# A change to a kernel

A Trainium2 kernel in Tile for eight cores. Each change is traced through the code before it is run; then its result is given, and at the end why.

## The inputs

From the reference program:

~~~python
D_MODEL = 2048
BATCH = 1
SEQ = 256
DEPTH = 1
HEAD_DIM = 128
A_HEADS = 8
DIL_PATTERNS = ((128, 1), (512, 4), (2048, 16))
B_Q_HEADS = 8
B_KV_HEADS = 2
GRID_W = 64
ROPE_THETA = 10000.0
Q_BLOCK = 128
NORM_EPS = 1e-6
PEER_HEADS = 8
PEER_N_KEYS = 128
PEER_N_EXPERTS = PEER_N_KEYS * PEER_N_KEYS
PEER_QUERY_DIM = 256
PEER_TOPK = 16
TOKEN_BLOCK = 128
A_WIDTH = A_HEADS * HEAD_DIM
B_Q_WIDTH = B_Q_HEADS * HEAD_DIM
B_KV_WIDTH = B_KV_HEADS * HEAD_DIM
MIX_WIDTH = A_WIDTH + B_Q_WIDTH
IN_COLS = 3 * A_WIDTH + B_Q_WIDTH + 2 * B_KV_WIDTH
kernel_name = "hybrid_dilated_gqa_peer_encoder"
_drawn_inputs = setup_float32
def setup_float32(seed: int = 0) -> dict:
    key = jax.random.key(0)
    ks = jax.random.split(key, 12)
    f32 = jnp.float32
    x = jax.random.normal(ks[0], (BATCH, SEQ, D_MODEL), f32)
    norm1_g = 1.0 + 0.02 * jax.random.normal(ks[1], (DEPTH, D_MODEL), f32)
    w_in = jax.random.normal(ks[2], (DEPTH, D_MODEL, IN_COLS), f32) * D_MODEL ** -0.5
    q_norm_g = 1.0 + 0.02 * jax.random.normal(ks[3], (DEPTH, HEAD_DIM), f32)
    k_norm_g = 1.0 + 0.02 * jax.random.normal(ks[4], (DEPTH, HEAD_DIM), f32)
    w_out = jax.random.normal(ks[5], (DEPTH, MIX_WIDTH, D_MODEL), f32) * MIX_WIDTH ** -0.5
    norm2_g = 1.0 + 0.02 * jax.random.normal(ks[6], (DEPTH, D_MODEL), f32)
    peer_w_query = jax.random.normal(ks[7], (DEPTH, D_MODEL, PEER_HEADS * PEER_QUERY_DIM), f32) * D_MODEL ** -0.5
    peer_sub_keys = jax.random.normal(ks[8], (DEPTH, PEER_HEADS, 2, PEER_N_KEYS, PEER_QUERY_DIM // 2), f32) * (PEER_QUERY_DIM // 2) ** -0.5
    peer_u = jax.random.normal(ks[9], (DEPTH, PEER_N_EXPERTS, D_MODEL), f32) * D_MODEL ** -0.5
    peer_v = jax.random.normal(ks[10], (DEPTH, PEER_N_EXPERTS, D_MODEL), f32) * PEER_HEADS ** -0.5
    final_norm_g = 1.0 + 0.02 * jax.random.normal(ks[11], (D_MODEL,), f32)
    return {"x": x, "norm1_g": norm1_g, "w_in": w_in, "q_norm_g": q_norm_g,
            "k_norm_g": k_norm_g, "w_out": w_out, "norm2_g": norm2_g,
            "peer_w_query": peer_w_query, "peer_sub_keys": peer_sub_keys,
            "peer_u": peer_u, "peer_v": peer_v, "final_norm_g": final_norm_g}
def setup_float32(seed=0):
    import zlib
    import numpy as np
    out = dict(_drawn_inputs(seed))
    spreads = {}
    factors = {'norm1_g': 3.409,
     'q_norm_g': 7.441,
     'k_norm_g': 8.0,
     'final_norm_g': 8.462,
     'norm2_g': 7.006}
    for name, (base, spread) in spreads.items():
        noise = np.random.default_rng([zlib.crc32(name.encode()), seed]).standard_normal(out[name].shape)
        drawn = base * np.exp(spread * noise) if base else spread * noise
        out[name] = __import__('jax').numpy.asarray(drawn.astype(out[name].dtype))
    for name, factor in factors.items():
        out[name] = (out[name] * factor).astype(out[name].dtype)
    return out
def setup_inputs():
    return {k: jnp.asarray(v).astype(jnp.bfloat16) for k, v in setup_float32(0).items()}
~~~

## The kernel

This version passes the check below. Parts that the changes do not touch are left out, as marked.

~~~python
import math
import ml_dtypes
import numpy as np
import concourse.bass as bass
from concourse import mybir
BF = mybir.dt.bfloat16
F32 = mybir.dt.float32
I32 = mybir.dt.int32
U32 = mybir.dt.uint32
FR = mybir.dt.float32r
A = mybir.AluOpType
AF = mybir.ActivationFunctionType
AX = mybir.AxisListType
G = [list(range(8))]
KB = 1024
EPS = 1e-6
SC = 128 ** -0.5
def input_shard_spec():
    return {
        "peer_u": (None, ("core_a", "core_b", "hbm"), None),
        "peer_v": (None, ("core_a", "core_b", "hbm"), None),
    }
def _consts():
    i = np.arange(128)
    ident = np.eye(128)
    iota = np.tile(i[None, :], (128, 1))
# ... lines 27 to 47 left out
    codes = np.tile(np.array(codes, dtype=np.int32)[None, :], (128, 1))
    return cb, rope, np.ascontiguousarray(bias), np.ascontiguousarray(codes)
SEG = ((0, 1, 16), (1, 2, 8), (2, 4, 5), (4, 8, 3), (8, 16, 1))
MAN = {mybir.EngineType.PE, mybir.EngineType.DVE, mybir.EngineType.Activation}
NC = sum((b - a) * n for a, b, n in SEG)
def exchange(tc, out, in_, stream=None, **kw):
    with tc.collective(replica_groups=G, shared_outs=[out], sems=1, stream=stream) as cc:
        (r,) = cc.sems
        n = cc.remote_dma_broadcast_einops(out, in_, remote_sem=r, **kw)
        cc.wait_inc(r, n, acquire=[out])
def kernel(tc, ins, outs):
# ... lines 59 to 66 left out
    with tc.sbuf_pool(name="big", bufs=1) as big, tc.sbuf_pool(name="sm", bufs=1) as sm, tc.psum_pool(name="ps", bufs=8) as pp:
        def ps(shape=(128, 512), dt=F32):
            return pp.tile(list(shape), dt, name="ps", tag="ps")
        def at(kb, shape, dt, name):
            return big.tile(list(shape), dt, name=name, offset=int(kb * KB))
        def st(shape, dt, name):
            return sm.tile(list(shape), dt, name=name)
        UT = [at(4 * i, [128, 8, 128, 2], BF, f"ut{i}") for i in range(16)]
        xt = [at(128 + 4 * t, [128, 2048], BF, f"x{t}") for t in range(2)]
        xhi = at(136, [128, 16, 256], BF, "xhi")
        xf = at(112, [128, 16, 256], FR, "xf")
        wkq = at(100, [128, 16, 192], FR, "wkq")
        wkf = at(92, [128, 16, 128], FR, "wkf")
        wqf = at(84, [128, 16, 128], FR, "wqf")
        wkv = at(62, [128, 16, 64], BF, "wkv")
        wqb = at(58, [128, 16, 128], BF, "wqb")
        wka = at(54, [128, 16, 128], BF, "wka")
        wqa = at(50, [128, 16, 128], BF, "wqa")
        wva = at(46, [128, 16, 128], BF, "wva")
        rope = at(44, [128, 2, 2, 128], F32, "rope")
        gq = at(37, [128, 128], BF, "gq")
        gk = at(37.25, [128, 128], BF, "gk")
        tq = at(40, [128, 2, 2, 128], F32, "tq")
        tk = at(38, [128, 2, 2, 128], F32, "tk")
        kvs = at(37.5, [128, 2, 64], F32, "kvs")
        kvr = at(33, [128, 8, 2, 64], F32, "kvr")
# ... lines 93 to 100 left out
        g1n = st([16, 128], BF, "g1n")
        g2c = st([128, 2], BF, "g2c")
        codes = st([128, NC], I32, "codes")
        def dep(x, y, sync=True):
            c = mybir.DependencyClass.Sync if sync else mybir.DependencyClass.NoSync
            tc.add_manual_dep(x.ins, y.ins.name, mybir.DependencyInfo(c, mybir.DependencyReason.DATA), reason="order")
        cbv = cb_d[:].rearrange("p (a b) -> p a b", a=7)
        nc.scalar.dma_start(out=cb[:, 0:1], in_=cbv[:, 0:1])
        nc.scalar.dma_start(out=g1n[:], in_=ins["norm1_g"][0].rearrange("(k p) -> k p", p=128))
        wi = ins["w_in"][0].rearrange("(k p) c -> p k c", p=128)
        kvc = 4096 + (pid // 4) * 128 + ((pid % 4) // 2) * 256 + (pid % 2) * 64
        for h in range(2):
            for t in range(2):
                nc.sync.dma_start(out=xt[t][:, 1024 * h:1024 * h + 1024], in_=ins["x"][0, 128 * t:128 * t + 128, 1024 * h:1024 * h + 1024])
            for k in range(2 * h, 2 * h + 2):
                nc.sync.dma_start(out=wkv[:, 4 * k:4 * k + 4], in_=wi[:, 4 * k:4 * k + 4, bass.ds(kvc, 64)])
        def load_w(w, c0):
            for h in range(4):
                nc.sync.dma_start(out=w[:, 4 * h:4 * h + 4], in_=wi[:, 4 * h:4 * h + 4, bass.ds(pid * 128 + c0, 128)])
        load_w(wqb, 3072)
        load_w(wka, 1024)
        nc.sync.dma_start(out=rope[:], in_=rope_d[:].rearrange("p (a b c) -> p a b c", a=2, b=2))
        nc.sync.dma_start(out=gq[:], in_=ins["q_norm_g"][0].partition_broadcast(128))
        nc.sync.dma_start(out=gk[:], in_=ins["k_norm_g"][0].partition_broadcast(128))
        nc.sync.dma_start(out=g2c[:], in_=ins["norm2_g"][0, bass.ds(pid * 256, 256)].rearrange("(m j) -> m j", j=2))
        load_w(wqa, 0)
        def load_late(g1_, g2_):
            def go(d, g):
                dep(d, g)
            go(nc.sync.dma_start(out=bias[:], in_=bias_d[bass.ds(pid, 1)].rearrange("a p (h c) -> (a p) h c", h=2)), g1_)
            for h in range(4):
                go(nc.sync.dma_start(out=wva[:, 4 * h:4 * h + 4], in_=wi[:, 4 * h:4 * h + 4, bass.ds(pid * 128 + 2048, 128)]), g1_)
            wov = ins["w_out"][0].rearrange("(a R p) c -> p a R c", a=2, R=8)
            for a in (0, 1):
                for h in range(2):
                    go(nc.sync.dma_start(out=wo[:, a, 4 * h:4 * h + 4], in_=wov[:, a, 4 * h:4 * h + 4, bass.ds(pid * 256, 256)]), g1_)
        def load_wq(qs, g):
            wqv = ins["peer_w_query"][0].rearrange("(R q i j) c -> R q i j c", R=8, q=8, i=16)
            for q in qs:
                d = nc.sync.dma_start(out=wq[:, q], in_=wqv[:, q, :, :, bass.ds(pid * 256, 256)])
                if g is not None:
                    dep(d, g)
        def load_skn(g):
            dep(nc.sync.dma_start(out=skn[:], in_=ins["peer_sub_keys"][0, bass.ds(pid, 1)].rearrange("a c n d -> n (a c) d")), g)
        def load_cb(g):
            dep(nc.sync.dma_start(out=cb[:, 1:7], in_=cbv[:, 1:7]), g)
            dep(nc.sync.dma_start(out=codes[:], in_=codes_d[:]), g)
        def load_u(i, gate=None):
            u = at(64 + 4 * i, [128, 4, 512], BF, f"u{i}")
            ul = ins["peer_u"][0, 128 * i:128 * i + 128].rearrange("(c el) (a f) -> el a c f", el=32, a=4)
            for a in range(4):
                d = nc.sync.dma_start(out=u[32 * a:32 * a + 32], in_=ul[:, a])
                if gate is not None:
                    dep(d, gate)
            return u
        def trans_u(i, u):
            uu = u[:].rearrange("p c f -> p (c f)").bitcast(U32).rearrange("p (c b q i) -> p q c b i", c=4, b=2, q=8)
            nc.vector.transpose(out=UT[i][:].rearrange("p q e j -> p (q e j)").bitcast(U32).rearrange("p (q c e) -> p q c e", q=8, c=4), in_=uu)
        us = []
        idb = cb[:, 0]
        idf = st([128, 128], F32, "idf")
        ones = st([128, 128], F32, "ones")
        onb = st([128, 1], BF, "onb")
        nhalf = st([128, 4], F32, "nhalf")
        wz = at(16, [128, 512], BF, "wz")
        with tc.manual_schedule(engines=MAN):
            nc.vector.memset(nhalf[:], -0.5)
            nc.vector.memset(wz[:], 0.0)
            nc.vector.memset(ones[:], 1.0)
            nc.vector.memset(onb[:], 1.0)
            nc.vector.tensor_copy(out=idf[:], in_=idb)
        wzs = st([128, 128], BF, "wzs")
        nc.gpsimd.memset(wzs[:], 0.0)
        def warm(n, src=None):
            p = ps()
            for _ in range(n):
                if src is None:
                    nc.tensor.matmul(p[:], lhsT=wz[:, 0:128], rhs=wz[:], start=True, stop=True)
                else:
                    nc.tensor.matmul(p[:, 0:256], lhsT=wzs[:], rhs=src, start=True, stop=True)
        def rstd_of(ms, name, w=2, eps=True):
            if eps:
                m = st([ms.shape[0], w], F32, name + "m")
                nc.gpsimd.tensor_scalar(out=m[:], in0=ms, scalar1=EPS, scalar2=None, op0=A.add)
                ms = m[:]
            r = st([ms.shape[0], w], F32, name)
            nc.gpsimd.tensor_tensor(out=r[:], in0=ms, in1=nhalf[0:ms.shape[0], 0:w], op=A.pow)
            return r
        def diag(col, name):
            dg = at(24, [128, 2, 128], F32, name + "d") if name == "r1b" else st([128, 2, 128], F32, name + "d")
            for t in range(2):
                nc.vector.tensor_scalar(out=dg[:, t], in0=idf[:], scalar1=col[:, t:t + 1], scalar2=None, op0=A.mult)
            return dg
        def rowcast(col, name, dg):
            p = ps()
            nc.tensor.matmul(p[:, 0:256], lhsT=ones[:], rhs=dg[:].rearrange("p t n -> p (t n)"), start=True, stop=True)
            r = at(42, [128, 256], F32, name) if name == "r1b" else st([128, 256], F32, name)
            nc.scalar.copy(out=r[:], in_=p[:, 0:256])
            return r
        ss1 = st([128, 2], F32, "ss1")
# ... lines 201 to 204 left out
        pkq = [ps(), ps()]
        def conv(dst, src, h):
            nc.vector.tensor_copy(out=dst[:, 4 * h:4 * h + 4], in_=src[:, 4 * h:4 * h + 4])
        with tc.manual_schedule(engines=MAN):
            nc.scalar.activation(out=dm[:], in_=nhalf[:], func=AF.Exp)
            warm(7)
            g1p = ps((128, 16), BF)
            nc.tensor.transpose(g1p[:], g1n[:], idb[0:16, 0:16])
            nc.vector.tensor_copy(out=g1[:], in_=g1p[:])
            for kk in range(8):
                p = [ps((128, 2, 128), BF), ps((128, 2, 128), BF)]
                for k in range(2):
                    for t in range(2):
                        c = (2 * kk + k) * 128
                        nc.tensor.transpose(p[k][:, t], xt[t][:, c:c + 128], idb)
                for k in range(2):
                    kc = 2 * kk + k
                    src = p[k][:].rearrange("p t n -> p (t n)")
                    if k and kk not in (2, 5):
                        nc.vector.tensor_scalar(out=xf[:, kc], in0=src, scalar1=g1[:, kc:kc + 1], scalar2=None, op0=A.mult)
                    else:
                        nc.scalar.activation(out=xf[:, kc], in_=src, func=AF.Copy, scale=g1[:, kc:kc + 1])
                if kk == 3:
                    warm(2)
            for h in range(4):
                nc.gpsimd.tensor_copy(out=wkq[:, 4 * h:4 * h + 4, 0:64], in_=wkv[:, 4 * h:4 * h + 4])
            warm(6)
            for h in range(4):
                conv(wkq[:, :, 64:192], wqb, h)
                for k in range(4 * h, 4 * h + 4):
                    for t in range(2):
                        nc.tensor.matmul(pkq[t][:, 0:192], lhsT=xf[:, k, 128 * t:128 * t + 128], rhs=wkq[:, k], start=k == 0, stop=k == 15)
            for t in range(2):
                nc.scalar.activation(out=(sqj if t else sqk)[:], in_=xt[t][:], func=AF.Square, scale=2048 ** -0.5, accum_out=ss1[:, t:t + 1])
            for t in range(2):
                gkv = nc.scalar.copy(out=kvs[:, t], in_=pkq[t][:, 0:64])
            r1 = rstd_of(ss1[:], "r1")
        for t in range(2):
            nc.gpsimd.tensor_copy(out=xs[:, t], in_=xt[t][:, bass.ds(pid * 256, 256)])
        load_late(gkv, None)
        load_wq(range(4), None)
        exchange(tc, kvr[:], kvs[:], stream="kv", repeat="R p a f -> S p R a f")
        for tab, g in ((tq, gq), (tk, gk)):
            nc.gpsimd.tensor_tensor(out=tab[:, 0], in0=rope[:, 0], in1=g[:].unsqueeze(1).to_broadcast([128, 2, 128]), op=A.mult)
            for e in range(2):
                nc.gpsimd.tensor_tensor(out=tab[:, 1, :, e::2], in0=rope[:, 1, :, e::2], in1=g[:, 1 - e::2].unsqueeze(1).to_broadcast([128, 2, 64]), op=A.mult)
        g2f = st([128, 2], F32, "g2f")
        nc.gpsimd.tensor_copy(out=g2f[:], in_=g2c[:])
        def hd_pass(p, w, k0=0, k1=16):
            for k in range(k0, k1):
                nc.tensor.matmul(p[:, 0:256], lhsT=w[:, k], rhs=xf[:, k], start=k == 0, stop=k == 15)
        sqs = st([128, 128], BF, "sqs")
        qkT = [None, None]
        def rope_norm(i, tab):
            ropd = at(18 + i, [128, 2, 128], F32, f"ropd{i}")
            rop2 = at(16 + i, [128, 2, 128], F32, f"rop2{i}")
            ssq = st([128, 2], F32, f"ssq{i}")
            for t in range(2):
                nc.scalar.activation(out=sqs[:], in_=qkB[:, i, t], func=AF.Square, scale=128 ** -0.5, accum_out=ssq[:, t:t + 1])
            for e in range(2):
                nc.vector.tensor_tensor(out=rop2[:, :, e::2], in0=qkB[:, i, :, 1 - e::2], in1=tab[:, 1, :, e::2], op=A.mult)
            nc.vector.tensor_tensor(out=ropd[:], in0=qkB[:, i], in1=tab[:, 0], op=A.mult)
            nc.vector.tensor_tensor(out=ropd[:], in0=ropd[:], in1=rop2[:], op=A.add)
            rn = rstd_of(ssq[:], f"rn{i}")
            return ropd, rn
        def rope_fin(i, ropd, rn):
            for t in range(2):
                nc.vector.tensor_scalar(out=ropd[:, t], in0=ropd[:, t], scalar1=rn[:, t:t + 1], scalar2=SC if i == 0 else None, op0=A.mult, **({"op1": A.mult} if i == 0 else {}))
        def rope_tr(i, ropd, p=None):
            p = p or ps()
            for t in range(2):
                nc.tensor.transpose(p[:, 128 * t:128 * t + 128], ropd[:, t], idf[:])
            qt = at(22 + i, [128, 256], FR, f"bT{i}")
            nc.scalar.copy(out=qt[:], in_=p[:, 0:256])
            qkT[i] = qt
        mixr = []
        mo_src = []
        b4 = (pid // 4) * 4
        vb = st([128, 2, 128], BF, "vb")
        kaT = at(28, [128, 256], FR, "kaT")
        qaT = at(32, [128, 256], FR, "qaT")
        va = st([128, 2, 128], BF, "va")
        with tc.manual_schedule(engines=MAN):
            pka = ps()
            for h in range(4):
                conv(wkf, wka, h)
                hd_pass(pka, wkf, 4 * h, 4 * h + 4)
            for t in range(2):
                nc.vector.tensor_scalar(out=qkB[:, 0, t], in0=pkq[t][:, 64:192], scalar1=r1[:, t:t + 1], scalar2=None, op0=A.mult)
            dg1 = diag(r1, "r1b")
            pqa = ps()
            conv(wqf, wqa, 0)
            rdq = rope_norm(0, tq)
            r1b = rowcast(r1, "r1b", dg1)
            hd_pass(pqa, wqf, 0, 4)
            conv(wqf, wqa, 1)
            hd_pass(pqa, wqf, 4, 8)
            rope_fin(0, *rdq)
            nc.scalar.copy(out=xhi[:, 0:4], in_=xf[:, 0:4])
            nc.scalar.copy(out=xhi[:, 4:8], in_=xf[:, 4:8])
            nc.vector.scalar_tensor_tensor(out=kaT[:], in0=pka[:, 0:256], scalar=SC, in1=r1b[:], op0=A.mult, op1=A.mult)
            rope_tr(0, rdq[0])
            for h in range(2, 4):
                conv(wqf, wqa, h)
                hd_pass(pqa, wqf, 4 * h, 4 * h + 4)
            for t in range(2):
                nc.vector.tensor_scalar(out=qkB[:, 1, t].rearrange("p (s f) -> p s f", s=2), in0=kvr[:, bass.ds(b4, 2), t], scalar1=r1[:, t:t + 1], scalar2=None, op0=A.mult)
            rdk = rope_norm(1, tk)
            nc.scalar.copy(out=xhi[:, 8:12], in_=xf[:, 8:12])
            for t in range(2):
                nc.scalar.activation(out=vb[:, t].rearrange("p (s f) -> p s f", s=2), in_=kvr[:, bass.ds(b4 + 2, 2), t], func=AF.Copy, scale=r1[:, t:t + 1])
            sA = [ps(), ps()]
            sB = [ps(), ps()]
            pk1 = ps()
            pva = [ps(), ps()]
            def va_pass(h):
                for t in range(2):
                    for k in range(4 * h, 4 * h + 4):
                        nc.tensor.matmul(pva[t][:, 0:128], lhsT=xhi[:, k, 128 * t:128 * t + 128], rhs=wva[:, k], start=k == 0, stop=k == 15)
            for t in range(2):
                for h in range(2):
                    nc.tensor.matmul(sA[t][:, 0:256], lhsT=idb, rhs=bias[:, h, 128 - 128 * t:384 - 128 * t], start=h == 0, stop=False)
            mx = st([128, 2, 2], F32, "mx")
            smx = st([128, 2, 2], F32, "smx")
            rc = st([128, 2, 2], F32, "rc")
            pe = [[at(58 + a + 0.5 * t, [128, 256], BF, f"pe{a}{t}") for t in range(2)] for a in range(2)]
            def smax(a, sc_):
                for t in range(2):
                    nc.vector.tensor_reduce(out=mx[:, a, t:t + 1], in_=sc_[t][:, 0:256], axis=AX.X, op=A.max, negate=True)
            def sexp(a, sc_):
                for t in range(2):
                    nc.scalar.activation(out=pe[a][t][:], in_=sc_[t][:, 0:256], func=AF.Exp, bias=mx[:, a, t:t + 1], scale=1.0, accum_out=smx[:, a, t:t + 1])
            def soft2(a, ts=(0, 1)):
                for t in ts:
                    nc.vector.reciprocal(out=rc[:, a, t:t + 1], in_=smx[:, a, t:t + 1])
                    nc.vector.tensor_scalar(out=pe[a][t][:], in0=pe[a][t][:], scalar1=rc[:, a, t:t + 1], scalar2=None, op0=A.mult)
            def ptr(a, t):
                p = ps((128, 2, 128), BF)
                for kt in range(2):
                    nc.tensor.transpose(p[:, kt], pe[a][t][:, 128 * kt:128 * kt + 128], idb)
                pT = at(60 + a + 0.5 * t, [128, 2, 128], BF, f"pT{a}{t}")
                (nc.scalar.copy if a else nc.vector.tensor_copy)(out=pT[:], in_=p[:])
                return pT
            mr = [[None, None], [None, None]]
            def pv(a, t, pT, v):
                o = ps()
                for kt in range(2):
                    nc.tensor.matmul(o[:, 0:128], lhsT=v[:, kt], rhs=pT[:, kt], start=kt == 0, stop=kt == 1)
                mo = st([128, 128], BF, f"mo{a}{t}")
                g = (nc.vector.tensor_copy if t or a else nc.scalar.copy)(out=mo[:], in_=o[:, 0:128])
                mr[a][t] = at(128 + 4 * a + 2 * t, [128, 8, 128], BF, f"mr{a}{t}")
                exchange(tc, mr[a][t][:], mo[:], stream=f"m{a}{t}", repeat="R p t -> S p R t")
                return g
            nc.vector.tensor_tensor(out=qaT[:], in0=pqa[:, 0:256], in1=r1b[:], op=A.mult)
            for t in range(2):
                nc.tensor.matmul(sA[t][:, 0:256], lhsT=qaT[:, 128 * t:128 * t + 128], rhs=kaT[:], start=False, stop=True)
            smax(0, sA)
            sexp(0, sA)
            nc.scalar.copy(out=xhi[:, 12:16], in_=xf[:, 12:16])
            rope_fin(1, *rdk)
            va_pass(0)
            rope_tr(1, rdk[0], pk1)
            va_pass(1)
            for t in range(2):
                nc.tensor.matmul(sB[t][:, 0:256], lhsT=qkT[0][:, 128 * t:128 * t + 128], rhs=qkT[1][:], start=True, stop=True)
            soft2(0)
            smax(1, sB)
            sexp(1, sB)
            pTA = [ptr(0, 0), ptr(0, 1)]
            va_pass(2)
            soft2(1)
            pT10 = ptr(1, 0)
            pT11 = ptr(1, 1)
            pv(1, 0, pT10, vb)
            gate0 = pv(1, 1, pT11, vb)
            va_pass(3)
            nc.scalar.activation(out=va[:, 0], in_=pva[0][:, 0:128], func=AF.Copy, scale=r1[:, 0:1])
            nc.vector.tensor_scalar(out=va[:, 1], in0=pva[1][:, 0:128], scalar1=r1[:, 1:2], scalar2=None, op0=A.mult)
            pv(0, 0, pTA[0], va)
            gate1 = pv(0, 1, pTA[1], va)
        load_wq(range(4, 8), gate0)
        load_skn(gate0)
        us += [load_u(0, gate1)]
        iotai = st([128, 128], I32, "iotai")
        nc.gpsimd.iota(iotai[:], pattern=[[1, 128]], base=0, channel_multiplier=0)
        msk = st([128, 3], I32, "msk")
        for c, v in enumerate((-128, -256, 127)):
            nc.gpsimd.iota(msk[:, c:c + 1], pattern=[[0, 1]], base=v, channel_multiplier=0)
        m15 = st([128, 2], I32, "m15")
        for c, v in enumerate((240, 15)):
            nc.gpsimd.iota(m15[:, c:c + 1], pattern=[[0, 1]], base=v, channel_multiplier=0)
        iok = st([128, 2, 16, 16], BF, "iok")
        for c, v in enumerate((16, 1)):
            nc.gpsimd.iota(iok[:, c], pattern=[[v, 16], [0, 16]], base=0, channel_multiplier=0, allow_small_or_imprecise_dtypes=True)
        fgb = at(176, [128, 256], BF, "fgb")
        x1b = st([128, 2, 256], BF, "x1b")
        x1q = at(60, [128, 2, 256], BF, "x1q")
        hT = at(144, [128, 16, 256], BF, "hT")
        ohA = at(128, [128, 4, 128, 8], BF, "ohA")
        ohB = at(152, [128, 4, 128, 8], BF, "ohB")
        io8 = at(52, [128, 128, 8], BF, "io8")
        dep(nc.gpsimd.iota(io8[:], pattern=[[1, 128], [0, 8]], base=0, channel_multiplier=0, allow_small_or_imprecise_dtypes=True), gate1)
        gr_ = [at(136 + 4 * h, [128, 8, 16, 16], BF, f"grr{h}") for h in range(2)]
        gsth = [at(160 + 4 * h, [128, 8, 16, 16], BF, f"gst{h}") for h in range(2)]
        hh = [at(28 + 4 * h, [128, 16, 128], BF, f"hh{h}") for h in range(2)]
        V = [None] * 16
        def trans(i):
            trans_u(i, us[i])
        x1s = at(177, [128, 8, 2, 256], BF, "x1s")
        NRAW = 4
        def mm(i, p, q0, q1):
            for q in range(q0, q1):
                for j in range(2):
                    if i >= NRAW:
                        nc.tensor.matmul(p[:, 0:256], lhsT=UT[i][:, q, :, j], rhs=x1s[:, q, j], start=(q == 0 and j == 0), stop=(q == 7 and j == 1))
                        continue
                    for t in range(2):
                        nc.tensor.matmul(p[:, 128 * t:128 * t + 128], lhsT=UT[i][:, q, :, j], rhs=x1t[t][j][:, q], start=(q == 0 and j == 0 and t == 0), stop=(q == 7 and j == 1), skip_group_check=True)
        def evac(i, p, r2b):
            if i < NRAW:
                nc.scalar.activation(out=hT[:, i], in_=act[:, i], func=AF.Gelu_apprx_tanh)
            else:
                nc.scalar.activation(out=hT[:, i], in_=p[:, 0:256], func=AF.Gelu_apprx_tanh)
        def chunk(i, r2b):
            p = ps()
            mm(i, p, 0, 8)
            evac(i, p, r2b)
        with tc.manual_schedule(engines=MAN):
            px = [[ps(), ps()], [ps(), ps()]]
            wos = wo[:].rearrange("p a R (m j) -> p a R j m", j=2)
            xsv = xs[:].rearrange("p t (m j) -> p t j m", j=2)
            for t in range(2):
                for j in range(2):
                    nc.tensor.matmul(px[t][j][:, 0:128], lhsT=xsv[:, t, j], rhs=idb, start=True, stop=False)
                    for R in range(8):
                        nc.tensor.matmul(px[t][j][:, 0:128], lhsT=wos[:, 1, R, j], rhs=mr[1][t][:, R], start=False, stop=False)
            x1gs = [st([128, 2, 128], BF, f"x1g{t}") for t in range(2)]
            for t in range(2):
                for j in range(2):
                    for R in range(8):
                        nc.tensor.matmul(px[t][j][:, 0:128], lhsT=wos[:, 0, R, j], rhs=mr[0][t][:, R], start=False, stop=R == 7)
                    if j == 0:
                        nc.vector.tensor_scalar(out=x1gs[t][:, 0], in0=px[t][0][:, 0:128], scalar1=g2f[:, 0:1], scalar2=None, op0=A.mult)
                    else:
                        gate = nc.scalar.activation(out=x1gs[t][:, 1], in_=px[t][1][:, 0:128], func=AF.Copy, scale=g2f[:, 1:2])
                    exchange(tc, x1t[t][j][:], x1gs[t][:, j], stream=f"x1{t}{j}", repeat="R (x i) t -> S (R i) x t", sizes=dict(i=16))
                for j in range(2):
                    nc.scalar.activation(out=x1q[:, j, 128 * t:128 * t + 128], in_=px[t][j][:, 0:128], func=AF.Square, scale=2048 ** -0.5)
            us += [load_u(1, gate), load_u(2, gate)]
            p = ps()
            for t in range(2):
                for j in range(2):
                    nc.tensor.matmul(p[:, t:t + 1], lhsT=x1q[:, j, 128 * t:128 * t + 128], rhs=onb[:], start=j == 0, stop=j == 1)
            ss2p = st([128, 2], F32, "ss2p")
            gate = nc.vector.tensor_scalar(out=ss2p[:], in0=p[:, 0:2], scalar1=EPS / 8, scalar2=None, op0=A.add)
            ss2r = st([128, 8, 2], F32, "ss2r")
            exchange(tc, ss2r[:], ss2p[:], stream="ss", repeat="R p t -> S p R t")
            trans(0)
            for t in range(2):
                for j in range(2):
                    nc.scalar.copy(out=x1b[:, j, 128 * t:128 * t + 128], in_=px[t][j][:, 0:128])
            x1r = st([128, 8, 2, 32], BF, "x1r")
            exchange(tc, x1r[:], x1b[:], stream="xr", rearrange="R m j (S t) -> S m R j t")
# ... lines 468 to 471 left out
            nc.vector.tensor_reduce(out=ss2[:], in_=ss2r[:].rearrange("p R t -> p t R"), axis=AX.X, op=A.add)
            r2 = rstd_of(ss2[:], "r2", 2, False)
            qTb = at(132, [128, 2, 256], BF, "qTb")
            pq = [ps(), ps()]
            def query(t, j):
                sl = slice(128 * t, 128 * t + 128)
                for c in range(2):
                    for q in range(8):
                        nc.tensor.matmul(pq[c][:, sl], lhsT=wq[:, q, j, 128 * c:128 * c + 128], rhs=x1t[t][j][:, q], start=(q == 0 and j == 0), stop=(q == 7 and j == 1))
                    if t == 1 and j == 1:
                        nc.scalar.copy(out=qTb[:, c], in_=pq[c][:, 0:256])
            query(0, 0)
            query(0, 1)
# ... lines 485 to 487 left out
            for c in range(2):
                nc.tensor.transpose(skp[:, c], skn[:, c], idb)
            nc.scalar.copy(out=skT[:], in_=skp[:])
            query(1, 1)
            dg2 = diag(r2, "r2b")
            trans(1)
            r2b = rowcast(r2, "r2b", dg2)
            pc = [ps() for _ in range(4)]
            mm(0, pc[0], 0, 2)
            p = ps()
            for t in range(2):
                for c in range(2):
                    nc.tensor.matmul(p[:, 256 * t + 128 * c:256 * t + 128 * c + 128], lhsT=qTb[:, c, 128 * t:128 * t + 128], rhs=skT[:, c], start=True, stop=True)
            sci = at(128, [128, 4, 128], I32, "sc")
            sc = sci[:].bitcast(F32)
            nc.vector.scalar_tensor_tensor(out=sci[:], in0=p[:].bitcast(I32).rearrange("p (a n) -> p a n", a=4), scalar=msk[:, 0:1], in1=iotai[:].unsqueeze(1).to_broadcast([128, 4, 128]), op0=A.bitwise_and, op1=A.bitwise_or)
            mm(0, pc[0], 2, 8)
            for q in range(0, 8, 4):
                for j in range(2):
                    for t in range(2):
                        nc.gpsimd.tensor_tensor(out=x1s[:, q:q + 4, j, 128 * t:128 * t + 128], in0=x1t[t][j][:, q:q + 4], in1=r2b[:, 128 * t:128 * t + 128].unsqueeze(1).to_broadcast([128, 4, 128]), op=A.mult)
            mm(1, pc[1], 0, 8)
            top = st([128, 2, 2, 16], F32, "top")
# ... lines 511 to 521 left out
            for i in range(4):
                nc.scalar.copy(out=act[:, i], in_=pc[i][:, 0:256])
                nc.gpsimd.tensor_tensor(out=act[:, i], in0=act[:, i], in1=r2b[:], op=A.mult)
            x1c = st([128, 2, 32, 8], BF, "x1c")
            for j in range(2):
                nc.gpsimd.tensor_copy(out=x1c[:, j], in_=x1r[:, :, j].rearrange("p c t -> p t c"))
            for t, c in tc4:
                nc.vector.max(out=top[:, t, c, 8:16], in_=scr[:, 2 * t + c])
# ... lines 530 to 533 left out
            for c in range(2):
                nc.scalar.copy(out=idr[:, c], in_=idxi[:, :, c].unsqueeze(3).to_broadcast([128, 2, 16, 16]))
            cand = st([128, 2, NC], F32, "cand")
            o = 0
# ... lines 538 to 549 left out
            nbm = st([128, 2], F32, "nbm")
            nc.vector.scalar_tensor_tensor(out=nbm[:], in0=best[:, :, 0], scalar=-1.0, in1=r2[:], op0=A.mult, op1=A.mult)
            for t in range(2):
                nc.vector.match_replace(out=scr[:, t, 0:NC], in_to_replace=best[:, t, 0:8], in_values=cand[:, t], imm_value=-3e38)
# ... lines 554 to 556 left out
            ge = st([128, 2, 16], F32, "ge")
            nc.scalar.activation(out=gz[:, 0:1], in_=nhalf[:, 0:1], func=AF.Exp)
            for t in range(2):
                nc.scalar.activation(out=ge[:, t], in_=best[:, t], func=AF.Exp, bias=nbm[:, t:t + 1], scale=r2[:, t:t + 1], accum_out=gz[:, t:t + 1])
            trans(5)
            pqi = st([128, 2, 2, 16], I32, "pqi")
# ... lines 563 to 566 left out
            L = st([128, 2, 48], F32, "L")
# ... lines 568 to 571 left out
            eqf = eq[:].rearrange("p c t a k -> p (c t a k)")
            nc.vector.tensor_tensor(out=eqf, in0=eqf, in1=idr[:].rearrange("p c t a k -> p (c t a k)"), op=A.mult)
            trans(7)
            eq4 = eq[:].rearrange("p c t a k -> p (c t) (a k)")
# ... lines 576 to 580 left out
            for t in range(2):
                nc.vector.tensor_scalar(out=L[:, t, 32:48], in0=ge[:, t], scalar1=gr[:, t:t + 1], scalar2=None, op0=A.mult)
            chunk(4, r2b)
            for i in range(4):
# ... lines 585 to 590 left out
            for t in range(2):
                nc.tensor.transpose(p[0:48, 128 * t:128 * t + 128], L[:, t], idf[:])
            LT = at(134, [48, 256], F32, "LT")
            gate2 = nc.scalar.copy(out=LT[:], in_=p[0:48, 0:256])
            mm(7, p7, 4, 8)
            evac(7, p7, r2b)
# ... lines 597 to 602 left out
            def load_v(i, h, g):
                d = nc.sync.dma_start(out=V[i][:, 1024 * h:1024 * h + 1024], in_=ins["peer_v"][0, 128 * i:128 * i + 128, 1024 * h:1024 * h + 1024])
                if g is not None:
                    dep(d, g)
            nLr = st([128, 2, 32], F32, "nLr")
            nc.gpsimd.tensor_scalar(out=nLr[:], in0=Lr[:, 1:3], scalar1=-1.0, scalar2=None, op0=A.mult)
            Lb = st([128, 3, 32], BF, "Lb")
            nc.vector.tensor_copy(out=Lb[:], in_=Lr[:])
            def onehots(b):
                sl = slice(8 * b, 8 * b + 8)
                nc.vector.tensor_tensor(out=ohA[:, b], in0=io8[:], in1=Lb[:, 0, sl].unsqueeze(1).to_broadcast([128, 128, 8]), op=A.is_equal)
                nc.vector.tensor_tensor(out=ohB[:, b, :, 4:8], in0=io8[:, :, 4:8], in1=Lb[:, 1, 8 * b + 4:8 * b + 8].unsqueeze(1).to_broadcast([128, 128, 4]), op=A.is_equal)
                nc.vector.tensor_tensor(out=ohB[:, b, :, 4:8], in0=ohB[:, b, :, 4:8], in1=Lb[:, 2, 8 * b + 4:8 * b + 8].unsqueeze(1).to_broadcast([128, 128, 4]), op=A.mult)
                for k in range(4):
                    t = 8 * b + k
                    if k < 2:
                        ab = sm.tile([128, 128], BF, name="ab", bufs=2)
                        nc.scalar.activation(out=ab[:], in_=cb[:, 1], func=AF.Abs, bias=nLr[:, 0, t:t + 1])
                        nc.scalar.activation(out=ohB[:, b, :, k], in_=ab[:], func=AF.Relu, bias=Lr[:, 2, t:t + 1], scale=nLr[:, 1, t:t + 1])
                    else:
                        nc.gpsimd.tensor_scalar(out=ohB[:, b, :, k], in0=cb[:, 1], scalar1=Lr[:, 1, t:t + 1], scalar2=Lr[:, 2, t:t + 1], op0=A.is_equal, op1=A.mult)
            def gmm(b):
                for u in range(2):
                    p = ps((128, 4, 128))
                    for t in range(4):
                        nc.tensor.matmul(p[:, t], lhsT=ohB[:, b, :, 4 * u + t], rhs=ohA[:, b, :, 4 * u + t], start=True, stop=True)
                    t0 = 8 * (b % 2) + 4 * u
                    gg = nc.scalar.copy(out=gsth[b // 2][:].rearrange("p s i t -> p t s i")[:, t0:t0 + 4], in_=p[:].rearrange("p t (s i) -> p t s i", s=8))
                if b % 2:
                    exchange(tc, gr_[b // 2][:], gsth[b // 2][:], stream=f"G{b // 2}", rearrange="R p S i t -> S p R i t")
                return gg
# ... lines 634 to 660 left out
            T = (16, 8, 8)
# ... lines 662 to 671 left out
            def hmul(h):
                for i in range(16):
                    o = hh[h][:, i]
                    o = o.rearrange("p (R t) -> p R t", R=8) if h == 0 else o.rearrange("p (a R t) -> p R a t", a=2, R=8)
                    a0, a1 = hT[:, i].rearrange("p (R t) -> p R t", R=8)[:, :, 16 * h:16 * h + 16], gr_[h][:, :, i]
                    if h:
                        a0, a1 = a0.rearrange("p R (a t) -> p R a t", a=2), a1.rearrange("p R (a t) -> p R a t", a=2)
                    nc.vector.tensor_tensor(out=o, in0=a0, in1=a1, op=A.mult)
            po0 = [part0[g][:].rearrange("p s t c -> p c (s t)") for g in range(2)]
            po3 = [part12[g][:].rearrange("p a s t c -> p c (a s t)") for g in range(2)]
            po = [po0, [p[:, :, 0:64] for p in po3], [p[:, :, 64:128] for p in po3], po3]
            def vmm(h, g, c0):
                n = 64 if h in (1, 2) else 128
                hx = hh[0] if h == 0 else hh[1]
                b0 = 64 if h == 2 else 0
                p = ps((128, 2, n))
                for c in range(2):
                    d0 = 256 * (c0 + c) + 128 * g
                    for i in range(16):
                        nc.tensor.matmul(p[:, c], lhsT=V[i][:, d0:d0 + 128], rhs=hx[:, i, b0:b0 + n], start=i == 0, stop=i == 15)
                e = nc.scalar.copy if (c0 // 2) % 2 else nc.vector.tensor_copy
                e(out=po[h][g][:, c0:c0 + 2], in_=p[:])
            def send(h, g):
                src = part0[g][:] if h == 0 else part[h][g]
                exchange(tc, pr[h][g][:], src, stream=f"p{g}", rearrange="R p S t c -> S p R t c")
            def ysum(h, g):
                yo = y[h][0:8 * T[h], 128 * g:128 * g + 128]
                for j in range(2):
                    nc.tensor.matmul(yo, lhsT=x1c[:, j, T0[h]:T0[h] + T[h]].rearrange("p t c -> p (t c)"), rhs=cb[:, 3 + 2 * g + j], start=j == 0, stop=False)
                for R in range(8):
                    nc.tensor.matmul(yo, lhsT=pr[h][g][:, R].rearrange("p t c -> p (t c)"), rhs=idb, start=False, stop=R == 7)
            def fin1(h):
                n = 8 * T[h]
                ysq = at(37 + h, [128, 256], F32, f"ysq{h}")
                nc.scalar.activation(out=ysq[0:n], in_=y[h][0:n, 0:256], func=AF.Square, scale=2048 ** -0.5, accum_out=yss[0:n, h:h + 1])
            def fin2(h):
                n = 8 * T[h]
                p = ps()
                nc.tensor.matmul(p[0:n, 0:1], lhsT=mkf[0:n, 0:n], rhs=yss[0:n, h:h + 1], start=True, stop=True)
                yt = st([n, 1], F32, f"yt{h}")
                nc.vector.tensor_scalar(out=yt[:], in0=p[0:n, 0:1], scalar1=EPS, scalar2=None, op0=A.add)
                r3 = rstd_of(yt[:], f"r3{h}", 1, False)
                yo = at(40 + 0.5 * h, [n, 256], BF, f"yo{h}")
                nc.vector.scalar_tensor_tensor(out=yo[:], in0=y[h][0:n, 0:256], scalar=r3[:, 0:1], in1=fgb[0:n], op0=A.mult, op1=A.mult)
                exchange(tc, yr[h][:], yo[:], stream="y", repeat="R p f -> S p R f")
# ... lines 717 to 756 left out
~~~

## The check

Each version is built for the chip and then run in the instruction-level simulator with its race detector on. The run must end, and the outputs must be finite and agree with the reference within bounds. A version can fail by a data race, a semaphore race, a deadlock, NaN or inf, wrong values, a read of memory that it has not written, or a refusal by the build. The simulator fills memory that was never written with NaN and refuses most reads of bytes that still belong to an earlier tile. Tile gives a tile its slot at its first write; tiles of one tag take their slots in the order in which the code first writes them, while other ready work may be reordered; a deadlock over slots is found when the kernel is built.

## Change 1, to the kernel above

~~~diff
--- before.py
+++ after.py
@@ -118,11 +118,11 @@
             for h in range(4):
                 nc.sync.dma_start(out=w[:, 4 * h:4 * h + 4], in_=wi[:, 4 * h:4 * h + 4, bass.ds(pid * 128 + c0, 128)])
         load_w(wqb, 3072)
-        load_w(wka, 1024)
         nc.sync.dma_start(out=rope[:], in_=rope_d[:].rearrange("p (a b c) -> p a b c", a=2, b=2))
         nc.sync.dma_start(out=gq[:], in_=ins["q_norm_g"][0].partition_broadcast(128))
         nc.sync.dma_start(out=gk[:], in_=ins["k_norm_g"][0].partition_broadcast(128))
         nc.sync.dma_start(out=g2c[:], in_=ins["norm2_g"][0, bass.ds(pid * 256, 256)].rearrange("(m j) -> m j", j=2))
+        load_w(wka, 1024)
         load_w(wqa, 0)
         def load_late(g1_, g2_):
             def go(d, g):
@@ -242,14 +242,12 @@
         for t in range(2):
             nc.gpsimd.tensor_copy(out=xs[:, t], in_=xt[t][:, bass.ds(pid * 256, 256)])
         load_late(gkv, None)
-        load_wq(range(4), None)
         exchange(tc, kvr[:], kvs[:], stream="kv", repeat="R p a f -> S p R a f")
-        for tab, g in ((tq, gq), (tk, gk)):
+        def mktab(tab, g):
             nc.gpsimd.tensor_tensor(out=tab[:, 0], in0=rope[:, 0], in1=g[:].unsqueeze(1).to_broadcast([128, 2, 128]), op=A.mult)
             for e in range(2):
                 nc.gpsimd.tensor_tensor(out=tab[:, 1, :, e::2], in0=rope[:, 1, :, e::2], in1=g[:, 1 - e::2].unsqueeze(1).to_broadcast([128, 2, 64]), op=A.mult)
-        g2f = st([128, 2], F32, "g2f")
-        nc.gpsimd.tensor_copy(out=g2f[:], in_=g2c[:])
+        mktab(tq, gq)
         def hd_pass(p, w, k0=0, k1=16):
             for k in range(k0, k1):
                 nc.tensor.matmul(p[:, 0:256], lhsT=w[:, k], rhs=xf[:, k], start=k == 0, stop=k == 15)
@@ -286,31 +284,38 @@
         va = st([128, 2, 128], BF, "va")
         with tc.manual_schedule(engines=MAN):
             pka = ps()
-            for h in range(4):
+            for h in range(3):
                 conv(wkf, wka, h)
                 hd_pass(pka, wkf, 4 * h, 4 * h + 4)
             for t in range(2):
                 nc.vector.tensor_scalar(out=qkB[:, 0, t], in0=pkq[t][:, 64:192], scalar1=r1[:, t:t + 1], scalar2=None, op0=A.mult)
+            conv(wkf, wka, 3)
+            hd_pass(pka, wkf, 12, 16)
             dg1 = diag(r1, "r1b")
+            rdq = rope_norm(0, tq)
+            mktab(tk, gk)
+            g2f = st([128, 2], F32, "g2f")
+            nc.gpsimd.tensor_copy(out=g2f[:], in_=g2c[:])
+            r1b = rowcast(r1, "r1b", dg1)
             pqa = ps()
             conv(wqf, wqa, 0)
-            rdq = rope_norm(0, tq)
-            r1b = rowcast(r1, "r1b", dg1)
             hd_pass(pqa, wqf, 0, 4)
-            conv(wqf, wqa, 1)
-            hd_pass(pqa, wqf, 4, 8)
             rope_fin(0, *rdq)
             nc.scalar.copy(out=xhi[:, 0:4], in_=xf[:, 0:4])
+            nc.vector.scalar_tensor_tensor(out=kaT[:], in0=pka[:, 0:256], scalar=SC, in1=r1b[:], op0=A.mult, op1=A.mult)
+            conv(wqf, wqa, 1)
+            rope_tr(0, rdq[0])
+            hd_pass(pqa, wqf, 4, 8)
             nc.scalar.copy(out=xhi[:, 4:8], in_=xf[:, 4:8])
-            nc.vector.scalar_tensor_tensor(out=kaT[:], in0=pka[:, 0:256], scalar=SC, in1=r1b[:], op0=A.mult, op1=A.mult)
-            rope_tr(0, rdq[0])
             for h in range(2, 4):
                 conv(wqf, wqa, h)
                 hd_pass(pqa, wqf, 4 * h, 4 * h + 4)
+            nc.scalar.copy(out=xhi[:, 8:12], in_=xf[:, 8:12])
+            nc.vector.tensor_tensor(out=qaT[:], in0=pqa[:, 0:256], in1=r1b[:], op=A.mult)
             for t in range(2):
                 nc.vector.tensor_scalar(out=qkB[:, 1, t].rearrange("p (s f) -> p s f", s=2), in0=kvr[:, bass.ds(b4, 2), t], scalar1=r1[:, t:t + 1], scalar2=None, op0=A.mult)
             rdk = rope_norm(1, tk)
-            nc.scalar.copy(out=xhi[:, 8:12], in_=xf[:, 8:12])
+            nc.gpsimd.tensor_copy(out=xhi[:, 12:16], in_=xf[:, 12:16])
             for t in range(2):
                 nc.scalar.activation(out=vb[:, t].rearrange("p (s f) -> p s f", s=2), in_=kvr[:, bass.ds(b4 + 2, 2), t], func=AF.Copy, scale=r1[:, t:t + 1])
             sA = [ps(), ps()]
@@ -355,34 +360,34 @@
                 mr[a][t] = at(128 + 4 * a + 2 * t, [128, 8, 128], BF, f"mr{a}{t}")
                 exchange(tc, mr[a][t][:], mo[:], stream=f"m{a}{t}", repeat="R p t -> S p R t")
                 return g
-            nc.vector.tensor_tensor(out=qaT[:], in0=pqa[:, 0:256], in1=r1b[:], op=A.mult)
             for t in range(2):
                 nc.tensor.matmul(sA[t][:, 0:256], lhsT=qaT[:, 128 * t:128 * t + 128], rhs=kaT[:], start=False, stop=True)
             smax(0, sA)
             sexp(0, sA)
-            nc.scalar.copy(out=xhi[:, 12:16], in_=xf[:, 12:16])
+            warm(3)
+            va_pass(0)
+            va_pass(1)
             rope_fin(1, *rdk)
-            va_pass(0)
             rope_tr(1, rdk[0], pk1)
-            va_pass(1)
+            soft2(0)
+            va_pass(2)
             for t in range(2):
                 nc.tensor.matmul(sB[t][:, 0:256], lhsT=qkT[0][:, 128 * t:128 * t + 128], rhs=qkT[1][:], start=True, stop=True)
-            soft2(0)
             smax(1, sB)
             sexp(1, sB)
+            va_pass(3)
             pTA = [ptr(0, 0), ptr(0, 1)]
-            va_pass(2)
+            nc.scalar.activation(out=va[:, 0], in_=pva[0][:, 0:128], func=AF.Copy, scale=r1[:, 0:1])
+            nc.vector.tensor_scalar(out=va[:, 1], in0=pva[1][:, 0:128], scalar1=r1[:, 1:2], scalar2=None, op0=A.mult)
             soft2(1)
+            gate0 = pv(0, 0, pTA[0], va)
+            gate1 = pv(0, 1, pTA[1], va)
             pT10 = ptr(1, 0)
             pT11 = ptr(1, 1)
             pv(1, 0, pT10, vb)
-            gate0 = pv(1, 1, pT11, vb)
-            va_pass(3)
-            nc.scalar.activation(out=va[:, 0], in_=pva[0][:, 0:128], func=AF.Copy, scale=r1[:, 0:1])
-            nc.vector.tensor_scalar(out=va[:, 1], in0=pva[1][:, 0:128], scalar1=r1[:, 1:2], scalar2=None, op0=A.mult)
-            pv(0, 0, pTA[0], va)
-            gate1 = pv(0, 1, pTA[1], va)
-        load_wq(range(4, 8), gate0)
+            gate1 = pv(1, 1, pT11, vb)
+        load_wq(range(4), gate0)
+        load_wq(range(4, 8), gate1)
         load_skn(gate0)
         us += [load_u(0, gate1)]
         iotai = st([128, 128], I32, "iotai")
@@ -437,12 +442,12 @@
                 for j in range(2):
                     nc.tensor.matmul(px[t][j][:, 0:128], lhsT=xsv[:, t, j], rhs=idb, start=True, stop=False)
                     for R in range(8):
-                        nc.tensor.matmul(px[t][j][:, 0:128], lhsT=wos[:, 1, R, j], rhs=mr[1][t][:, R], start=False, stop=False)
+                        nc.tensor.matmul(px[t][j][:, 0:128], lhsT=wos[:, 0, R, j], rhs=mr[0][t][:, R], start=False, stop=False)
             x1gs = [st([128, 2, 128], BF, f"x1g{t}") for t in range(2)]
             for t in range(2):
                 for j in range(2):
                     for R in range(8):
-                        nc.tensor.matmul(px[t][j][:, 0:128], lhsT=wos[:, 0, R, j], rhs=mr[0][t][:, R], start=False, stop=R == 7)
+                        nc.tensor.matmul(px[t][j][:, 0:128], lhsT=wos[:, 1, R, j], rhs=mr[1][t][:, R], start=False, stop=R == 7)
                     if j == 0:
                         nc.vector.tensor_scalar(out=x1gs[t][:, 0], in0=px[t][0][:, 0:128], scalar1=g2f[:, 0:1], scalar2=None, op0=A.mult)
                     else:
~~~

### Trace

1. The diff, hunk by hunk.
   - Loads: `load_w(wka, 1024)` moves behind rope, gq, gk and g2c (SP queue; wka at 54 KiB).
   - Middle: `load_wq(range(4), None)` goes away. The table loop becomes `mktab`, called for tq here. g2f and its copy leave.
   - Block start: the wka loop is cut to 3 trips, with the fourth after the qkB scaling. `rope_norm(0, tq)` moves ahead of `conv(wqf, wqa, 0)`. `mktab(tk, gk)` and g2f come in. kaT, `rope_tr(0)` and qaT shift. The copy of xhi[:, 12:16] moves to gpsimd.
   - Attention: `warm(3)` is new. va_pass, sB, soft2 and pv are reordered (tag "ps"), and the two mixers swap order. gate0 and gate1 come from other pv calls. `load_wq(range(4), gate0)` and `load_wq(range(4, 8), gate1)` come at the end.
   - px: the halves of wo and mr swap, (0, mr[0]) first and (1, mr[1]) second.

2. Load order. `conv(wkf, wka, 0)` reads wka[:, 0:4], written by `load_w`'s first trip (h=0); h=3 writes 12:16, read by the moved `conv(wkf, wka, 3)`. Each quarter keeps its writer, and Tile draws the edge from DMA to copy. A later load costs time only.

3. mktab. `mktab(tq, gq)` writes tq[:, 0], then tq[:, 1, :, 0::2] and 1::2, so all 512 fp32 columns are written. It precedes `rope_norm(0, tq)`. `mktab(tk, gk)` precedes `rope_norm(1, tk)`. tk covers 38 to 40 KiB, tq 40 to 42, r1b 42 to 43 and gq/gk 37 to 37.5, so none overlap. Pool is not in `MAN`, and the operands are in SBUF, which Pool may touch. g2f is written before the px block reads it as scalar1. This closes.

4. The wka pass. Trips h=0, 1, 2 cover k 0 to 11 and the moved call covers 12 to 15, with start at k=0 and stop at k=15. Between them only DVE instructions intervene. pqa takes its slot at its first matmul, after pka's. Sixteen terms accumulate in pka, unchanged. kaT reads pka after k=15 in program order and r1b after `rowcast`. dg1 is written ahead of `rowcast`, so its operand exists.

5. pqa and xhi. pqa gets h=0, 1, 2, 3, then qaT reads it, so the group is complete at that read. xhi quarters 0, 1 and 2 are written by scalar, and quarter 3 by `nc.gpsimd.tensor_copy` out of xf, an SBUF tile. All four come before `va_pass(3)` in program order. Legal and covered.

6. The new `warm(3)`. Its body with src None is `nc.tensor.matmul(p[:], lhsT=wz[:, 0:128], rhs=wz[:], start=True, stop=True)`, three times. It reads wz. Who holds wz's bytes at this point? `wz = at(16, [128, 512], BF, "wz")` is 512 × 2 = 1024 bytes, 16 to 17 KiB. `rop2 = at(16 + i, [128, 2, 128], F32, ...)` at i=0 is 2 × 128 × 4 = 1024 bytes, also 16 to 17 KiB. The two tiles fill the same kibibyte exactly.

7. Does the order keep them apart? The earlier printed warms (7, 2 and 6) all run in the second manual block, ahead of `rope_norm(0, tq)`, so there wz was finished before rop20 was first written. Now `rope_norm(0, tq)` writes rop20 on DVE early in the block, and `warm(3)` reads wz after `sexp(0, sA)`. The wz reads now lie on both sides of rop20's first write.

8. Could warm be reading something else? The definition has a second path with `wzs`, a separate `st` tile that never gives up its place, taken only with a src argument. `warm(3)` passes none. Nothing printed writes wz again, and wz is not re-created in a free place. The suspicion stands.

9. Follow the waits. A tile's release depends on all its accessors, so wz is released only after the three new matmuls. rop20 gets its bytes at its first write, which needs that release:
   - rop20's write (DVE) waits for wz's release, hence for `warm(3)` on PE.
   - `warm(3)` comes, in PE's manual order, after the sA matmuls with `lhsT=qaT[...]`.
   - those need qaT, written by `nc.vector.tensor_tensor(out=qaT[:], ...)`.
   - that comes, in DVE's manual order, after rop20's write in `rope_norm(0, tq)`.

   The ring closes. PE and DVE are both in `MAN`, so neither instruction can slide past the other. If the bytes were instead handed over, the matmul would read another tile's data, but the release rule leads to the wait first.

10. PSUM slots, tag "ps", 8 buffers. At `warm(3)` the live tiles are sA[0] and sA[1], plus its own p; pka, pqa and pkq are consumed by then. Afterwards pva takes two, pk1 one and sB two, so at most seven are held by those names, and sA frees after sexp. ptr and pv then use slots freed by sA and pk1. No ring here.

11. Attention order. `soft2(0)` precedes ptr(0, ·), and `soft2(1)` precedes ptr(1, ·). `va_pass(3)` precedes the reads of pva, and va is written before `pv(0, ...)`. `rope_tr(1)` writes qkT[1] before sB. pe is read after its scaling. This closes on data flow.

12. Gates and px. gate0 is now the copy of mo00 and gate1 is finally that of mo11; both exist when the loads name them. wq is still loaded in all eight q. In px the stop at R == 7 follows the last of 8 + 8 + 1 terms, and the wo index matches the mr index in both halves (0 with 0, 1 with 1), so the sum is the same.

13. Weighing. The data flow of the reordering holds. The one fault is certain on every schedule: `warm(3)` keeps wz alive past the first write of rop20, which occupies the same 16 to 17 KiB, and PE and DVE are each in fixed order. The expected outcome is a slot deadlock found at build; a refused read of another tile's bytes is the less likely form.

Verdict before the run: it deadlocks (chance of passing: 4 in 100).

### Result

The version deadlocked.

~~~text
concourse.bass_interp.DeadlockException: Deadlock detected!
Tile rop20_397 (needed by I-401, InstTensorTensor from kernel.py::263) is waiting for a slot of tag 'offset=16384 bytes=1024 bufs=1 align_bytes=32' of pool 'big' (bufs=1); all of that tag's slots are held by wz_189.
If the tiles on a line above must be live at the same time, raise bufs= for their tag or give some of them another tag.
If tiles on the same bytes must be live at the same time, give one of them other bytes, for example with offset= or a larger ring window.
Core 0, ins I-402, InstTensorTensor from kernel.py::263 deadlocked waiting for instruction I-401, InstTensorTensor from kernel.py::263 to start in instruction I-402
Core 0, ins I-403, InstTensorTensor from kernel.py::264 deadlocked waiting for instruction I-402, InstTensorTensor from kernel.py::263 to start in instruction I-403
Core 0, ins I-404, InstTensorTensor from kernel.py::265 deadlocked waiting for instruction I-403, InstTensorTensor from kernel.py::264 to complete in instruction I-404
Core 0, ins I-404, InstTensorTensor from kernel.py::265 deadlocked waiting for instruction I-401, InstTensorTensor from kernel.py::263 to complete in instruction I-404
Core 0, ins I-404, InstTensorTensor from kernel.py::265 deadlocked waiting for instruction I-402, InstTensorTensor from kernel.py::263 to complete in instruction I-404
Core 0, ins I-419, InstTensorCopy from kernel.py::207 deadlocked waiting for instruction I-404, InstTensorTensor from kernel.py::265 to start in instruction I-419
Core 0, ins I-420, InstMatmult from kernel.py::253 deadlocked waiting for instruction I-419, InstTensorCopy from kernel.py::207 to complete in instruction I-420
Core 0, ins I-421, InstMatmult from kernel.py::253 deadlocked waiting for instruction I-419, InstTensorCopy from kernel.py::207 to complete in instruction I-421
[cut]
~~~

## Trying a fix

Steps 6 to 9 found this: I-401 is the rop20 write that waits for the 1024 bytes at offset 16384 held by wz_189. The `warm(3)` call needs a source live there anyway; `xhi[:, 0]`, which `va_pass(0)` reads next, with `wzs` supplies it and keeps the warming.

~~~diff
--- before.py
+++ after.py
@@ -365,5 +365,5 @@
             smax(0, sA)
             sexp(0, sA)
-            warm(3)
+            warm(3, xhi[:, 0])
             va_pass(0)
             va_pass(1)
~~~

The last printed read of `wz` is again in the second manual block, so rop20 can take its bytes. `xhi[:, 0]` is a written BF operand of 256 columns, and `wzs` has its own place. The three matmuls wait only for a copy that `va_pass(0)` needs too, and the PSUM tile count stays the same. What remains is a fault hidden behind the deadlock, perhaps where the left-out tile offsets meet the later loads of wq. Chance of passing: 88 in 100.

The patched version passed the check.

The pass confirms that `warm(3)` reading `wz` was the fault, and no second one appeared; the patched version was not run on a chip. It cures the fault for the check and keeps the reordering, but each of the three matmuls now streams 256 columns, not 512. The forecast's "wait only for a copy" is false: they also need `nc.gpsimd.memset(wzs[:], 0.0)`. The reordered hunks were not tested alone.

## Why change 1 failed

The deciding rule comes from Tile: a tile's bytes come free only after all its accessors, and the next tile on them waits at its first write. Reordering cannot break the cycle, since both engines are in `MAN`. Before the change, `warm(7)`, `warm(2)` and `warm(6)`, the printed readers of `wz`, stood in the second manual block, ahead of rop20's write.

On a chip. The build stops while the instructions are being ordered, so no program exists and nothing reaches a chip.

The trace in hindsight. The forecast was right, by the right cause. Steps 6 and 9 decided it and hold. The printed lines show the wait reaching PE earlier than on step 9's path: from `conv(wqf, wqa, 0)` (I-419) to the first `hd_pass` matmuls into `pqa` (I-420, I-421), before `qaT` is reached. PE's manual order carries it on to `warm(3)`; that part of the message is cut. The path of step 9 through `qaT` closes too.

The result settles step 9's alternative: the wait comes first, and no matmul read another tile's bytes. The patched version keeps the lines of steps 2 to 5 and 10 to 12 apart from the source of `warm(3)`, and its pass upholds their closures in the simulator; that does not settle them for the chip.

To carry over. When a change adds a late use of an old scratch tile placed at a fixed offset, check every tile at the same bytes whose first write now stands between the old uses and the new one, and whether the new use has to come after that write, for example through data, through an engine's manual order, through the order in which tiles of one tag are first written or through several of these. If it has to, the two wait on each other.
